# Start-up of the first FFN: modulation transpose straight out of PSUM, fold by partition quadrant, and a reordered RMS-norm launch with retuned warm-up matmuls

A Trainium2 kernel in Tile, reviewed for correctness before it was run.

## The reference

~~~python
import jax, jax.numpy as jnp
from jax import lax
import numpy as np
D_MODEL = 1024
BATCH = 1
SEQ = 256
DEPTH = 2
CTX_LEN = 256
GRID_W = 64
N_MOD = 9
D_FF = 2816
EPS = 1e-6
A_HEADS = 4
A_HEAD_DIM = 128
A_WIDTH = A_HEADS * A_HEAD_DIM
MLSTM_CHUNK = 128
CONV_W = 3
B_GROUPS = 4
B_GROUP_DIM = 128
B_WIDTH = B_GROUPS * B_GROUP_DIM
SGU_CHUNK = 128
EVEN_IN = 4 * A_WIDTH + 4 * A_HEADS + 2 * B_WIDTH
EVEN_MIX = A_WIDTH + B_WIDTH
C_HEADS = 16
C_KV_HEADS = 4
C_GROUP = C_HEADS // C_KV_HEADS
C_HEAD_DIM = 64
WINDOW = 128
ATTN_BLOCK = 128
ODD_QKV = (C_HEADS + 2 * C_KV_HEADS) * C_HEAD_DIM
ROPE_BASE = 10000.0
N_EVEN = (DEPTH + 1) // 2
N_ODD = DEPTH // 2
kernel_name = 'hybrid_mlstm_sgu_swa_dit_block'
f32 = jnp.float32
def _rms_norm(t):
    tf = t.astype(f32)
    return (tf * lax.rsqrt(jnp.mean(tf * tf, axis=-1, keepdims=True) + EPS)).astype(t.dtype)
def _modulation(s, w, b):
    m = s @ w + b
    return m.reshape(s.shape[0], N_MOD, 1, D_MODEL)
def _modulate(h, shift, scale):
    return _rms_norm(h) * (1.0 + scale) + shift
def _swiglu(h, w_in, w_out):
    g, u = jnp.split(h @ w_in, 2, axis=-1)
    return (jax.nn.silu(g) * u) @ w_out
def _axial_rope_tables(T):
    rows = T // GRID_W
    row, col = jnp.meshgrid(jnp.arange(rows), jnp.arange(GRID_W), indexing='ij')
    n_freq = C_HEAD_DIM // 4
    inv = ROPE_BASE ** (-jnp.arange(n_freq, dtype=f32) / n_freq)
    ang = jnp.concatenate([row.reshape(-1, 1).astype(f32) * inv,
                           col.reshape(-1, 1).astype(f32) * inv], axis=-1)
    return jnp.cos(ang), jnp.sin(ang)
def _apply_rope(t, cos, sin):
    x1, x2 = t[..., 0::2], t[..., 1::2]
    cs = cos[None, :, None, :].astype(t.dtype)
    sn = sin[None, :, None, :].astype(t.dtype)
    return jnp.stack([x1 * cs - x2 * sn, x1 * sn + x2 * cs], axis=-1).reshape(t.shape)
def _centred_depthwise_conv(x, w):
    C = x.shape[-1]
    return lax.conv_general_dilated(x, w[:, None, :].astype(x.dtype), window_strides=(1,),
                                    padding=[(CONV_W // 2, CONV_W // 2)],
                                    dimension_numbers=('NWC', 'WIO', 'NWC'),
                                    feature_group_count=C)
def _zero_state(B_):
    return (jnp.zeros((B_, A_HEADS, A_HEAD_DIM, A_HEAD_DIM), f32),
            jnp.zeros((B_, A_HEADS, A_HEAD_DIM), f32),
            jnp.zeros((B_, A_HEADS), f32))
def _mlstm_chunkwise(q, k, v, ig, lf, state):
    B_, H, T, d = q.shape
    L = MLSTM_CHUNK
    N = T // L
    q = q.reshape(B_, H, N, L, d)
    k = k.reshape(B_, H, N, L, d)
    v = v.reshape(B_, H, N, L, d)
    ig = ig.reshape(B_, H, N, L)
    b = jnp.cumsum(lf.reshape(B_, H, N, L), axis=-1)
    g = b[..., -1]
    a = g[..., None] - b + ig
    m_loc = jnp.max(a, axis=-1)
    w = jnp.exp(a - m_loc[..., None])
    C_loc = jnp.einsum('bhnl,bhnld,bhnle->bhnde', w, k, v)
    n_loc = jnp.einsum('bhnl,bhnld->bhnd', w, k)
    def step(carry, xs):
        C, n, m = carry
        g_j, m_loc_j, C_loc_j, n_loc_j = xs
        m_new = jnp.maximum(g_j + m, m_loc_j)
        dec = jnp.exp(g_j + m - m_new)
        add = jnp.exp(m_loc_j - m_new)
        C_new = dec[..., None, None] * C + add[..., None, None] * C_loc_j
        n_new = dec[..., None] * n + add[..., None] * n_loc_j
        return (C_new, n_new, m_new), (C, n, m)
    xs = (jnp.moveaxis(g, 2, 0), jnp.moveaxis(m_loc, 2, 0),
          jnp.moveaxis(C_loc, 2, 0), jnp.moveaxis(n_loc, 2, 0))
    final, (C_prev, n_prev, m_prev) = lax.scan(step, state, xs)
    C_prev = jnp.moveaxis(C_prev, 0, 2)
    n_prev = jnp.moveaxis(n_prev, 0, 2)
    m_prev = jnp.moveaxis(m_prev, 0, 2)
    e = b + m_prev[..., None]
    tril = jnp.tril(jnp.ones((L, L), dtype=bool))
    Dm = jnp.where(tril, b[..., :, None] - b[..., None, :] + ig[..., None, :], -jnp.inf)
    m_t = jnp.maximum(e, jnp.max(Dm, axis=-1))
    S = jnp.einsum('bhntd,bhnsd->bhnts', q, k) * jnp.exp(Dm - m_t[..., None])
    inter = jnp.exp(e - m_t)
    num = (jnp.einsum('bhnts,bhnse->bhnte', S, v)
           + inter[..., None] * jnp.einsum('bhntd,bhnde->bhnte', q, C_prev))
    den = jnp.sum(S, axis=-1) + inter * jnp.einsum('bhntd,bhnd->bhnt', q, n_prev)
    h = num / jnp.maximum(jnp.abs(den), jnp.exp(-m_t))[..., None]
    return h.reshape(B_, H, T, d), final
def _flip(ts):
    return tuple(jnp.flip(t, axis=2) for t in ts)
def _even_stream_inputs(n, w_in, conv_w, gate_b):
    B_, T, _ = n.shape
    p = n @ w_in
    qk, v, o, gates, uv = jnp.split(
        p, [2 * A_WIDTH, 3 * A_WIDTH, 4 * A_WIDTH, 4 * A_WIDTH + 4 * A_HEADS], axis=-1)
    q, k = jnp.split(jax.nn.silu(_centred_depthwise_conv(qk, conv_w)), 2, axis=-1)
    def heads(t):
        return t.reshape(B_, T, A_HEADS, A_HEAD_DIM).transpose(0, 2, 1, 3).astype(f32)
    q, k, v = heads(q), heads(k) * (A_HEAD_DIM ** -0.5), heads(v)
    gt = (gates.astype(f32) + gate_b.reshape(-1).astype(f32)).reshape(B_, T, 4, A_HEADS).transpose(2, 0, 3, 1)
    fwd = (gt[0], jax.nn.log_sigmoid(gt[1]))
    bwd = (gt[2], jax.nn.log_sigmoid(gt[3]))
    return (q, k, v), fwd, bwd, o, uv
def _spatial_gating(uv, norm_g, ws, sb):
    u, v = jnp.split(jax.nn.gelu(uv), 2, axis=-1)
    v = _rms_norm(v) * norm_g
    B_, T, _ = v.shape
    vb = v.reshape(B_, T // SGU_CHUNK, SGU_CHUNK, B_GROUPS, B_GROUP_DIM)
    mixed = jnp.einsum('gpq,bnqgc->bnpgc', ws, vb) + sb.T[:, :, None]
    return u * mixed.reshape(B_, T, B_WIDTH)
def _even_output(hsum, o, uv, mnorm, sgu_g, ws, sb, w_out):
    B_, H, T, d = hsum.shape
    hn = hsum * lax.rsqrt(jnp.mean(hsum * hsum, axis=-1, keepdims=True) + EPS) * mnorm[None, :, None, :].astype(f32)
    h_a = jax.nn.sigmoid(o) * hn.transpose(0, 2, 1, 3).reshape(B_, T, A_WIDTH).astype(o.dtype)
    h_b = _spatial_gating(uv, sgu_g, ws, sb)
    return jnp.concatenate([h_a, h_b], axis=-1) @ w_out
def _even_mixer(nx, nc, w_in, w_out, conv_w, gate_b, mnorm, sgu_g, ws, sb, need_ctx):
    qkv_c, fw_c, bw_c, o_c, uv_c = _even_stream_inputs(nc, w_in, conv_w, gate_b)
    qkv_x, fw_x, bw_x, o_x, uv_x = _even_stream_inputs(nx, w_in, conv_w, gate_b)
    zero = _zero_state(nx.shape[0])
    hc_f, st_f = _mlstm_chunkwise(*qkv_c, *fw_c, zero)
    hc_b, st_b = _mlstm_chunkwise(*_flip(qkv_c), *_flip(bw_c), zero)
    hx_f, _ = _mlstm_chunkwise(*qkv_x, *fw_x, st_f)
    hx_b, _ = _mlstm_chunkwise(*_flip(qkv_x), *_flip(bw_x), st_b)
    yx = _even_output(hx_f + jnp.flip(hx_b, axis=2), o_x, uv_x, mnorm, sgu_g, ws, sb, w_out)
    yc = None
    if need_ctx:
        yc = _even_output(hc_f + jnp.flip(hc_b, axis=2), o_c, uv_c, mnorm, sgu_g, ws, sb, w_out)
    return yx, yc
def _softmax_with_sink(sink, *scores):
    ref = scores[0]
    s0 = jnp.broadcast_to(sink[None, :, :, None, None].astype(f32), ref.shape[:-1] + (1,))
    p = jax.nn.softmax(jnp.concatenate([s0] + [s.astype(f32) for s in scores], axis=-1), axis=-1)
    parts = []
    off = 1
    for s in scores:
        parts.append(p[..., off:off + s.shape[-1]])
        off += s.shape[-1]
    return parts
def _window_attention(q, k, v, kc, vc, sink):
    B_, T, _, _ = q.shape
    nb = T // ATTN_BLOCK
    scale = C_HEAD_DIM ** -0.5
    qb = (q * scale).reshape(B_, nb, ATTN_BLOCK, C_KV_HEADS, C_GROUP, C_HEAD_DIM).transpose(1, 0, 2, 3, 4, 5)
    pad = ((0, 0), (ATTN_BLOCK, ATTN_BLOCK), (0, 0), (0, 0))
    kp, vp = jnp.pad(k, pad), jnp.pad(v, pad)
    offs = jnp.arange(ATTN_BLOCK)
    band_offs = jnp.arange(3 * ATTN_BLOCK) - ATTN_BLOCK
    def block(args):
        qj, j = args
        start = j * ATTN_BLOCK
        kj = lax.dynamic_slice_in_dim(kp, start, 3 * ATTN_BLOCK, axis=1)
        vj = lax.dynamic_slice_in_dim(vp, start, 3 * ATTN_BLOCK, axis=1)
        qpos = start + offs
        kpos = start + band_offs
        valid = (jnp.abs(qpos[:, None] - kpos[None, :]) <= WINDOW) & (kpos[None, :] >= 0) & (kpos[None, :] < T)
        s_band = jnp.where(valid, jnp.einsum('bqhgd,bkhd->bhgqk', qj, kj).astype(f32), -jnp.inf)
        s_ctx = jnp.einsum('bqhgd,bkhd->bhgqk', qj, kc)
        p_ctx, p_band = _softmax_with_sink(sink, s_ctx, s_band)
        return (jnp.einsum('bhgqk,bkhd->bqhgd', p_ctx.astype(vc.dtype), vc)
                + jnp.einsum('bhgqk,bkhd->bqhgd', p_band.astype(vj.dtype), vj))
    out = lax.map(block, (qb, jnp.arange(nb)))
    return out.transpose(1, 0, 2, 3, 4, 5).reshape(B_, T, C_HEADS * C_HEAD_DIM)
def _context_attention(qc, kc, vc, sink):
    B_, Tc = qc.shape[:2]
    q = (qc * (C_HEAD_DIM ** -0.5)).reshape(B_, Tc, C_KV_HEADS, C_GROUP, C_HEAD_DIM)
    (p,) = _softmax_with_sink(sink, jnp.einsum('bqhgd,bkhd->bhgqk', q, kc))
    return jnp.einsum('bhgqk,bkhd->bqhgd', p.astype(vc.dtype), vc).reshape(B_, Tc, C_HEADS * C_HEAD_DIM)
def _odd_mixer(nx, nc, w_qkv, w_out, sink, cos, sin, need_ctx):
    B_, T, _ = nx.shape
    Tc = nc.shape[1]
    qdim = C_HEADS * C_HEAD_DIM
    kvdim = C_KV_HEADS * C_HEAD_DIM
    q, k, v = jnp.split(nx @ w_qkv, [qdim, qdim + kvdim], axis=-1)
    q = _apply_rope(q.reshape(B_, T, C_HEADS, C_HEAD_DIM), cos, sin)
    k = _apply_rope(k.reshape(B_, T, C_KV_HEADS, C_HEAD_DIM), cos, sin)
    v = v.reshape(B_, T, C_KV_HEADS, C_HEAD_DIM)
    kc, vc = jnp.split(nc @ w_qkv[:, qdim:], 2, axis=-1)
    kc = kc.reshape(B_, Tc, C_KV_HEADS, C_HEAD_DIM)
    vc = vc.reshape(B_, Tc, C_KV_HEADS, C_HEAD_DIM)
    sink = sink.reshape(C_KV_HEADS, C_GROUP)
    yx = _window_attention(q, k, v, kc, vc, sink) @ w_out
    yc = None
    if need_ctx:
        qc = (nc @ w_qkv[:, :qdim]).reshape(B_, Tc, C_HEADS, C_HEAD_DIM)
        yc = _context_attention(qc, kc, vc, sink) @ w_out
    return yx, yc
def setup_inputs(seed: int = 0) -> dict:
    key = jax.random.key(seed)
    ks = jax.random.split(key, 20)
    D = D_MODEL
    def nrm(k, shape, scale):
        return jax.random.normal(k, shape, jnp.float32) * scale
    is_forget = jnp.array([0.0, 1.0, 0.0, 1.0], jnp.float32)[:, None]
    forget_lin = jnp.linspace(3.0, 6.0, A_HEADS, dtype=jnp.float32)[None, :]
    return {
        'x': nrm(ks[0], (BATCH, SEQ, D), 1.0),
        'c': nrm(ks[1], (BATCH, D), 1.0),
        'ctx': nrm(ks[2], (BATCH, CTX_LEN, D), 1.0),
        'c_ctx': nrm(ks[3], (D,), 1.0),
        'ada_w': nrm(ks[4], (DEPTH, D, N_MOD * D), 0.5 * D ** -0.5),
        'ada_b': nrm(ks[5], (DEPTH, N_MOD * D), 0.02),
        'ffn_w_in': nrm(ks[6], (DEPTH, 2, D, 2 * D_FF), D ** -0.5),
        'ffn_w_out': nrm(ks[7], (DEPTH, 2, D_FF, D), D_FF ** -0.5),
        'even_w_in': nrm(ks[8], (N_EVEN, D, EVEN_IN), D ** -0.5),
        'even_w_out': nrm(ks[9], (N_EVEN, EVEN_MIX, D), EVEN_MIX ** -0.5),
        'mlstm_conv': nrm(ks[10], (N_EVEN, CONV_W, 2 * A_WIDTH), CONV_W ** -0.5),
        'mlstm_gate_b': is_forget * forget_lin + nrm(ks[11], (N_EVEN, 4, A_HEADS), 0.1),
        'mlstm_norm': 1.0 + nrm(ks[12], (N_EVEN, A_HEADS, A_HEAD_DIM), 0.05),
        'sgu_norm': 1.0 + nrm(ks[13], (N_EVEN, B_WIDTH), 0.05),
        'sgu_ws': nrm(ks[14], (N_EVEN, B_GROUPS, SGU_CHUNK, SGU_CHUNK), SGU_CHUNK ** -0.5),
        'sgu_b': 1.0 + nrm(ks[15], (N_EVEN, B_GROUPS, SGU_CHUNK), 0.1),
        'odd_w_qkv': nrm(ks[16], (N_ODD, D, ODD_QKV), D ** -0.5),
        'odd_w_out': nrm(ks[17], (N_ODD, C_HEADS * C_HEAD_DIM, D), (C_HEADS * C_HEAD_DIM) ** -0.5),
        'attn_sink': nrm(ks[18], (N_ODD, C_HEADS), 0.5),
        'final_norm': 1.0 + nrm(ks[19], (D,), 0.05),
    }
def reference(x, c, ctx, c_ctx, ada_w, ada_b, ffn_w_in, ffn_w_out, even_w_in, even_w_out,
              mlstm_conv, mlstm_gate_b, mlstm_norm, sgu_norm, sgu_ws, sgu_b,
              odd_w_qkv, odd_w_out, attn_sink, final_norm):
    cos, sin = _axial_rope_tables(x.shape[1])
    sc = jax.nn.silu(c)
    scc = jax.nn.silu(c_ctx)[None]
    h, hc = x, ctx
    for layer in range(DEPTH):
        last = layer == DEPTH - 1
        mod = _modulation(sc, ada_w[layer], ada_b[layer])
        modc = _modulation(scc, ada_w[layer], ada_b[layer])
        h = h + 0.5 * mod[:, 2] * _swiglu(_modulate(h, mod[:, 0], mod[:, 1]),
                                          ffn_w_in[layer, 0], ffn_w_out[layer, 0])
        hc = hc + 0.5 * modc[:, 2] * _swiglu(_modulate(hc, modc[:, 0], modc[:, 1]),
                                             ffn_w_in[layer, 0], ffn_w_out[layer, 0])
        nx = _modulate(h, mod[:, 3], mod[:, 4])
        nc = _modulate(hc, modc[:, 3], modc[:, 4])
        if layer % 2 == 0:
            e = layer // 2
            yx, yc = _even_mixer(nx, nc, even_w_in[e], even_w_out[e], mlstm_conv[e], mlstm_gate_b[e],
                                 mlstm_norm[e], sgu_norm[e], sgu_ws[e], sgu_b[e], not last)
        else:
            o = layer // 2
            yx, yc = _odd_mixer(nx, nc, odd_w_qkv[o], odd_w_out[o], attn_sink[o], cos, sin, not last)
        h = h + mod[:, 5] * yx
        h = h + 0.5 * mod[:, 8] * _swiglu(_modulate(h, mod[:, 6], mod[:, 7]),
                                          ffn_w_in[layer, 1], ffn_w_out[layer, 1])
        if not last:
            hc = hc + modc[:, 5] * yc
            hc = hc + 0.5 * modc[:, 8] * _swiglu(_modulate(hc, modc[:, 6], modc[:, 7]),
                                                 ffn_w_in[layer, 1], ffn_w_out[layer, 1])
    return _rms_norm(h) * final_norm
_drawn_inputs = setup_inputs
def setup_inputs(seed=0):
    import zlib
    import numpy as np
    out = dict(_drawn_inputs(seed))
    spreads = {}
    factors = {'mlstm_norm': 8.0, 'sgu_norm': 7.518, 'sgu_b': 3.764, 'attn_sink': 40.877}
    for name, (base, spread) in spreads.items():
        noise = np.random.default_rng([zlib.crc32(name.encode()), seed]).standard_normal(out[name].shape)
        drawn = base * np.exp(spread * noise) if base else spread * noise
        out[name] = __import__('jax').numpy.asarray(drawn.astype(out[name].dtype))
    for name, factor in factors.items():
        out[name] = (out[name] * factor).astype(out[name].dtype)
    return out
~~~

## The kernel before

This version passed the check below.

Parts that the change does not touch are left out, as marked.

~~~python
from contextlib import ExitStack
import numpy as np
import concourse.bass as bass
import concourse.tile as tile
from concourse import mybir
from concourse._compat import with_exitstack
F32 = mybir.dt.float32
F32R = mybir.dt.float32r
BF16 = mybir.dt.bfloat16
AF = mybir.ActivationFunctionType
ALU = mybir.AluOpType
AX = mybir.AxisListType
PSUM = bass.MemoryType.PSUM
D = 1024
DFF = 2816
EPS = 1e-6
KT = 8
NEG = -1e30
NOPS = 6
UNOPS = 6
HEAT = (27, 2, 4, 3, 1, 1)
PARTS = ((0, 8), (8, 16), (16, 22))
RAW = 3
XRAW = 3
RING = 5
FWD = tuple(range(8))
STARTS = {
    "e": ((("eg",), ("eqk", 0), ("eqk", 4), ("eqk", 1)), FWD),
    "eo": (tuple(("eo", m) for m in range(4)), (4, 5, 6, 7, 0, 1, 2, 3)),
    "o": ((("ok", 0), ("ok", 1), ("ov", 0), ("ov", 1)), FWD),
    "oo": (tuple(("oo", m) for m in range(4)), FWD),
}
for _l in range(2):
    for _i in range(2):
        STARTS[f"f{_l}{_i}"] = (tuple(("wi", _l, _i, s, f) for f in range(2) for s in range(2)), FWD)
def make_units():
# ... lines 37 to 39 left out
    def ffn(l, i):
        start(f"f{l}{i}")
        for p, (a, b) in enumerate(PARTS):
            for f in range(max(a, 2), b):
                units.append(("wi", l, i, 0, f))
# ... lines 45 to 63 left out
UNITS = make_units()
INDEX = {u: i for i, u in enumerate(UNITS)}
def unit_cols(u):
    return 768 if u[0] == "wo" and u[3] == 2 else 1024
def make_ada():
# ... lines 69 to 71 left out
    def spread(l, i, items):
        spans = []
        for u, n in INDEX.items():
            if u[:3] == ("wi", l, i):
                spans.extend([n] * 4)
            if u[:3] == ("wo", l, i) and u[3] < 2:
                spans.extend([n] * 2)
        for n, it in enumerate(items):
            out.append(("v", tuple(spans[min(16 * n + 8 * p, len(spans) - 1)] for p in range(2))) + it)
    spread(0, 0, halves(0, 2, 4, 3, 5, 7, 6))
# ... lines 82 to 84 left out
ADA = make_ada()
def make_groups():
    items = []
    for n, (mode, pos, _, _, _, width) in enumerate(ADA):
        for p in range(width // 256):
            at = n - 10 if mode == "s" else pos[p] + 2.5
# ... lines 91 to 103 left out
GROUPS, WFLAT = make_groups()
NEXT = {t: INDEX["st", n, 0] + 3.5 if n else len(UNITS) for t, n in
# ... lines 106 to 111 left out
LAST = [last(k, v) for k, v, _, _ in GROUPS]
C_ID, C_FOLD, C_N = 0, 128, 256
L_MF, L_MB, L_COS, L_SIN, L_SWP, L_N = 0, 128, 256, 512, 768, 896
S_C, S_AB, S_GB, S_CV, S_SB, S_SK, S_FN, S_N = 0, 16, 160, 161, 185, 189, 205, 213
M_WS, M_SG, M_MN, M_N = 0, 512, 1024, 1536
class Trunk:
    def __init__(self, ctx, tc, a):
        self.tc, self.nc, self.a, self.ctx = tc, tc.nc, a, ctx
        self.V, self.S, self.G, self.M = tc.nc.vector, tc.nc.scalar, tc.nc.gpsimd, tc.nc.tensor
        self.cp = ctx.enter_context(tc.tile_pool(name="cp", bufs=1))
        self.ring = ctx.enter_context(tc.tile_pool(name="ring", bufs=RING))
        self.tp = ctx.enter_context(tc.tile_pool(name="tp", bufs=5))
        self.pp = ctx.enter_context(tc.tile_pool(name="pp", bufs=8, space=PSUM))
# ... lines 125 to 131 left out
        self.where = {}
        for g, (k, v, _, _) in enumerate(GROUPS):
            if k == "u":
                c = 0
# ... lines 136 to 143 left out
        self.w = {}
        self.pe = [n for n, it in enumerate(ADA) if it[0] != "v"]
        self.ve = [(n, p) for n, it in enumerate(ADA) if it[0] == "v" for p in range(2)]
        self.vops = []
        self.lit = False
# ... lines 149 to 157 left out
    def tmp(self, name, dt=F32, cols=512):
        return self.tp.tile([128, cols], dt, tag="t", name=name)
    def small(self, name, cols=4):
        return self.tp.tile([128, cols], F32, tag="s", name=name, bufs=8)
    def bank(self, name="bank"):
        return self.pp.tile([128, 512], F32, tag="p", name=name)
    def pump(self):
        while self.dma_ptr < len(GROUPS):
# ... lines 166 to 176 left out
            t = pool.tile([128, 2048], F32, tag=tag, name=tag, bufs=n)
# ... lines 178 to 187 left out
    def widen(self, tag):
        self.extra = self.xs.enter_context(self.tc.tile_pool(name="x" + tag, bufs=1))
        self.limit = NEXT[tag]
        self.pump()
    def narrow(self):
        if self.extra is None:
            return
        while self.live[1]:
            assert self.half or self.prep_ptr < self.done_ptr + RING and self.prep()
            self.prep_lo()
        self.xs.close()
        self.extra = None
    def prep_lo(self):
        if self.half is None:
            return
        i, src, n, g = self.half
        self.half = None
        hi, lo = self.w[i]
        self.V.tensor_tensor(lo[:, :n], src, hi[:, :n].bitcast(F32), ALU.subtract)
        self.used(g)
    def prep(self):
# ... lines 209 to 212 left out
        if g not in self.raw:
            self.prep_lo()
            if g not in self.raw:
                return False
        n = unit_cols(UNITS[i])
        src = self.raw[g][:, c:c + n]
        hi = self.ring.tile([128, 1024], F32R, tag="wh", name="wh")
        lo = self.ring.tile([128, 1024], F32R, tag="wl", name="wl")
        self.S.copy(hi[:, :n], src)
        self.w[i] = (hi, lo)
        self.prep_ptr += 1
        self.prep_lo()
        self.half = (i, src, n, g)
        return True
    def weight(self, u):
        i = INDEX[u]
        while self.prep_ptr <= i:
            assert self.prep(), (u, self.dma_ptr, self.where[i])
        if self.half and self.half[0] == i:
            self.prep_lo()
        return self.w[i]
    def done(self, u, ahead=True):
        i = INDEX[u]
        assert i == self.done_ptr, (u, i, self.done_ptr)
# ... lines 237 to 241 left out
        if self.prep_ptr == len(UNITS):
            self.prep_lo()
    def sub(self):
        self.subs += 1
# ... lines 246 to 266 left out
    def vload(self, n, p, g):
# ... lines 268 to 270 left out
        def step(x, s):
            k = c0 // 128 + 2 * p + x
            self.V.tensor_tensor_reduce(
                self.dump, raw[:, 1024 * x:1024 * x + 1024], self.cb[:, s], 0.5 if j in (2, 8) else 1.0,
                self.AB[:, l, j, k:k + 1], ALU.mult, ALU.add, self.MOD[l, j][:, k, s:s + 1])
            if x == s == 1:
                self.used(g)
                if p == 1:
                    self.folded.add((l, j, c0))
                    if j % 3 == 1:
                        t = self.MOD[l, j][:, c0 // 128:c0 // 128 + 4, ss[0]:2]
                        self.V.tensor_scalar(t, t, 1.0, None, ALU.add)
        self.vops.extend(lambda x=x, s=s: step(x, s) for x in range(2) for s in ss)
    def vectors(self, pool):
        self.lit = False
        self.cb = pool.tile([128, 2, D], F32, name="cb")
        self.G.dma_start(self.cb, self.a["cond"].unsqueeze(0).to_broadcast([128, 2, D]))
        self.dump = self.tp.tile([128, D], BF16, tag="ada1", name="dump", bufs=2)
    def silu(self):
        for s in range(2):
            self.S.activation(self.cb[:, s], self.cb[:, s], AF.Silu)
        self.lit = True
    def later(self, *fns):
        for i, fn in enumerate(fns):
            self.soon.append((self.subs + 1 + i, fn))
        self.soon.sort(key=lambda t: t[0])
# ... lines 297 to 300 left out
    def flush(self):
        while self.soon:
            self.soon.pop(0)[1]()
    def ada(self):
        n = self.pe.pop(0)
        _, _, l, j, c0, w = ADA[n]
        ps = self.bank("pada")
        for r in range(w // 256):
            g = self.where["a", n, r][0]
            while g not in self.raw:
                assert self.prep_ptr < self.done_ptr + RING and self.prep()
            raw = self.raw[g]
            kn = 2048 // w
            for x in range(kn):
                k = kn * r + x
                q = k % 4
                self.M.matmul(ps[32 * q:32 * q + 32, 0:w], lhsT=self.SC[:, k, :],
                              rhs=raw[:, w * x:w * x + w], start=k < 4, stop=k >= 4, skip_group_check=True)
            self.used(g)
        self.posts.append((l, j, c0, w, ps))
    def post(self):
        while self.posts and len(self.folds) < 2:
            l, j, c0, w, ps = self.posts.pop(0)
            t0 = self.tmp("ada0")
            self.S.copy(t0[:, 0:w], ps[:, 0:w])
            t1 = self.tp.tile([128, 512], F32, tag="ada1", name="ada1", bufs=2)
            self.V.transpose(t1[:, 0:w], t0[:, 0:w])
            self.folds.append((l, j, c0, w, t1))
    def fold(self, most=9):
        for _ in range(min(most, len(self.folds))):
            l, j, c0, w, t1 = self.folds.pop(0)
            ps = self.bank("pfold")
            self.folded.add((l, j, c0))
            self.M.matmul(ps[:, 0:w // 16], lhsT=self.C[:, C_FOLD:C_FOLD + 128],
                          rhs=t1[:, 0:w].rearrange("p (c s) -> p c s", s=32)[:, :, 0:2], start=True, stop=True)
            v = ps[:, 0:w // 16].rearrange("p (t q s) -> p q t s", q=4, s=2)
            mod = self.MOD[l, j]
            ks = slice(c0 // 128, (c0 + w) // 128)
            for q in range(4):
                r = slice(32 * q, 32 * q + 32)
                self.V.scalar_tensor_tensor(
                    mod[r, ks, :], v[r, q], 0.5 if j in (2, 8) else 1.0,
                    self.AB[r, l, j, ks].unsqueeze(2).to_broadcast([32, w // 128, 2]),
                    ALU.mult, ALU.add)
    def mm3(self, ps, wh, wl, xh, xl, start, stop):
        self.M.matmul(ps, lhsT=wh, rhs=xh, start=start, stop=False)
        self.M.matmul(ps, lhsT=wh, rhs=xl, start=False, stop=False)
        self.M.matmul(ps, lhsT=wl, rhs=xh, start=False, stop=stop)
    def unit(self, u, ps, lo, hi, kn=KT, src=None):
        wh, wl = self.weight(u)
        xh, xl = src or self.X
        for kt in range(kn):
            c = slice(128 * kt, 128 * kt + 128)
            self.mm3(ps, wh[:, c], wl[:, c], xh[kt][:, lo:hi], xl[kt][:, lo:hi], kt == 0, kt == kn - 1)
            if kt % 2:
                self.sub()
    def start(self, *args, **kw):
        pss = [self.bank() for _ in range(4)]
        for _ in self.steps(pss, *args, **kw):
            self.sub()
        return pss
    def steps(self, pss, tag, spans, src=None, mid=None, first=False):
        order = STARTS[tag][1]
        xh, xl = src or self.X
        for n in range(KT // 2):
            u = ("st", tag, n)
            w = self.weight(u)
            for b, (x, wi, xi) in enumerate(((0, 0, 0), (0, 1, 0), (1, 0, 0), (1, 1, 0), (0, 0, 1), (1, 0, 1))):
                kt = order[2 * n + x]
                for i, (lo, hi) in enumerate(spans):
                    c = 512 * x + 128 * i
                    self.M.matmul(pss[i][:, 0:hi - lo], lhsT=w[wi][:, c:c + 128], rhs=(xh, xl)[xi][kt][:, lo:hi],
# ... lines 373 to 379 left out
        while self.prep_ptr < self.done_ptr + RING - 1 and self.prep():
            pass
    def heat(self, n):
        ps = self.bank("heat")
        for _ in range(n):
            self.M.matmul(ps[:, 0:128], lhsT=self.ONE, rhs=self.ONE, start=True, stop=True)
    def setup(self):
        nc, a, V, S = self.nc, self.a, self.V, self.S
        cp = self.cp
        self.SM = cp.tile([128, S_N], F32, name="SM")
        self.C = cp.tile([128, C_N], F32, name="C")
        self.A = [None] * KT
        self.SS = cp.tile([128, 512], F32, name="SS")
        self.AX = cp.tile([128, KT, 256], F32, name="AX")
        self.SC = cp.tile([128, KT, 32], F32, name="SC")
        self.ONE = cp.tile([128, 128], F32, name="ONE")
        self.NHF = cp.tile([128, 4], F32, name="NHF")
        self.IDB = cp.tile([128, 128], BF16, name="IDB")
        self.MKB = cp.tile([128, 2, 128], BF16, name="MKB")
        mods = cp.tile([128, 18, KT, 2], F32, name="mods")
        self.H = cp.tile([128, KT, 512], F32, name="H")
        self.NH = cp.tile([128, KT, 512], F32R, tag="NH", name="NH")
        self.X = [[self.NH[:, k] for k in range(KT)], [None] * KT]
        self.MOD = {(l, j): mods[:, 9 * l + j] for l in range(2) for j in range(9)}
        nc.sync.dma_start(self.SM, a["small"])
        xv = a["xt"].rearrange("(k p) t -> p k t", p=128)
# ... lines 406 to 412 left out
        S.activation(self.SC[:, :, 0:2], self.SM[:, S_C:S_C + 16].rearrange("p (k s) -> p k s", s=2), AF.Silu)
        self.AB = self.SM[:, S_AB:S_AB + 144].rearrange("p (l j t) -> p l j t", l=2, j=9)
        V.tensor_scalar(self.AB[:, 0, 1, :], self.AB[:, 0, 1, :], 1.0, None, ALU.add)
        V.tensor_scalar(self.AB[:, :, 2::6, :], self.AB[:, :, 2::6, :], 0.5, None, ALU.mult)
        self.ID = self.C[:, C_ID:C_ID + 128]
        self.heat(HEAT[0])
        for k in range(KT):
            self.add_squares()
            self.square(k, 0, 512)
        V.tensor_copy(self.IDB, self.ID)
    def masks(self):
        t = self.tmp("mk")
        self.G.dma_start(t[:, 0:256], self.a["late"][:, L_MF:L_MF + 256])
        self.G.tensor_copy(self.MKB, t[:, 0:256].rearrange("p (d s) -> p d s", d=2))
    def square(self, m, lo, hi):
        t = self.SS if m == 0 else self.tmp("sq")
        self.S.activation(t[:, lo:hi], self.H[:, m, lo:hi], AF.Square)
        self.SQ = t
        if m:
            self.adds.append((t, lo, hi))
    def add_squares(self):
        for t, lo, hi in self.adds:
            self.V.tensor_tensor(self.SS[:, lo:hi], self.SS[:, lo:hi], t[:, lo:hi], ALU.add)
        self.adds = []
    def rstd(self):
        V, M = self.V, self.M
        self.adds = []
        ms, r = self.small("ms"), self.small("r")
        for n, src in enumerate((self.SQ, self.SS)):
            ps = self.bank("pss")
            for t in range(4):
                M.matmul(ps[:, t:t + 1], lhsT=src[:, 128 * t:128 * t + 128], rhs=self.ONE[:, 0:1], start=True, stop=True)
            self.heat(HEAT[4 + n])
            if n:
                V.scalar_tensor_tensor(ms, ps[:, 0:4], 1.0 / D, ms, ALU.mult, ALU.add)
            else:
                V.tensor_scalar(ms, ps[:, 0:4], 1.0 / D, EPS, ALU.mult, ALU.add)
        self.G.tensor_tensor(r, ms, self.NHF, ALU.pow)
        self.ada()
        self.post()
        self.heat(HEAT[1])
        R = self.bank("pR")
        for t in range(4):
            M.matmul(R[:, 128 * t:128 * t + 128], lhsT=r[:, t:t + 1].to_broadcast([128, 128]), rhs=self.ID, start=True, stop=True)
        return R
    def low(self, k):
        t = self.X[1][k] = self.cp.tile([128, 512], F32R, tag=f"NL{k}", name="NL")
        return t
    def prescale(self, m, lo, hi):
        l, _, jc = self.next
        sc = self.MOD[l, jc]
        assert (l, jc, 0) in self.folded and (l, jc, 512) in self.folded, (l, jc)
        for s in range(lo // 256, hi // 256):
            if s:
                t = self.AX[:, m]
            else:
                t = self.A[m] = self.cp.tile([128, 512], F32, tag=f"NL{m}", name="A")
            self.S.activation(t[:, 0:256], self.H[:, m, 256 * s:256 * s + 256], AF.Copy, scale=sc[:, m, s:s + 1])
    def defer(self, m):
        l, js, jc = self.next
        assert all((l, j, c) in self.folded for j in (js, jc) for c in (0, 512)), self.next
        c, b = self.MOD[l, jc][:, m, 1:2], self.MOD[l, js][:, :, 1:2].to_broadcast([128, KT, 2])
        x, y = slice(256, 512), slice(254, 256)
        hi, lo = self.NH[:, m], self.low(m)
        if m == 0:
            self.S.copy(self.NH[:, :, y], b)
        self.S.activation(hi[:, x], self.H[:, m, x], AF.Copy, scale=c)
        V = self.V
        def rest():
            V.tensor_tensor(lo[:, y], b[:, m], hi[:, y].bitcast(F32), ALU.subtract)
            V.scalar_tensor_tensor(lo[:, x], self.H[:, m, x], c, hi[:, x].bitcast(F32), ALU.mult, ALU.subtract)
        return rest
    def launch(self, l, js, jc):
        V, S = self.V, self.S
        sh, sc = self.MOD[l, js], self.MOD[l, jc]
        self.R = self.rstd()
        def plain(*ks):
            for k in ks:
                t = self.A[k] = self.cp.tile([128, 512], F32, tag=f"NL{k}", name="A")
                V.tensor_tensor(t, self.H[:, k], self.R, ALU.mult)
        def emit(*ks, lo=None):
            us = {}
            for k in ks:
                u = us[k] = self.tmp("nt")
                for s in range(2):
                    q = slice(256 * s, 256 * s + 256)
                    S.activation(self.NH[:, k, q], self.A[k][:, q], AF.Identity, scale=sc[:, k, s:s + 1], bias=sh[:, k, s:s + 1])
                if lo:
                    lo()
                for s in range(2):
                    q = slice(256 * s, 256 * s + 256)
                    V.tensor_scalar(u[:, q], self.A[k][:, q], sc[:, k, s:s + 1], sh[:, k, s:s + 1], ALU.mult, ALU.add)
            for k in ks:
                V.tensor_tensor(self.low(k), us[k], self.NH[:, k].bitcast(F32), ALU.subtract)
        def mid(n, b, i):
            if n == 3:
                return
            if i == 3 and b in (0, 2):
                self.ada()
                self.post()
            if i == 3 and b == 0:
                self.prep()
                self.prep_lo()
            if i == 0 and b in (3, 4):
                self.fold(1)
            if i == 0 and b == 4:
                emit(2 * n + 2, 2 * n + 3)
                if n < 2:
                    plain(2 * n + 4, 2 * n + 5)
        plain(0, 1)
        self.fold(1)
        self.ada()
        self.post()
        self.prep()
        self.heat(HEAT[2])
        self.fold(1)
        self.heat(HEAT[3])
        emit(0, 1, lo=self.prep_lo)
        plain(2, 3)
        return mid
    def gated(self, ps, m, gate, lo, hi):
        for c in range(lo, hi, 256):
            q = slice(c, c + 256)
            self.V.scalar_tensor_tensor(self.H[:, m, q], ps[:, c - lo:c - lo + 256], gate[:, m, c // 256:c // 256 + 1],
                                        self.H[:, m, q], ALU.mult, ALU.add)
    def moments(self, s):
        ps = self.bank("pss")
        ms, r = self.small("ms"), self.small("r")
        for x in range(2):
            t = 2 * s + x
            srcs = (self.SS, self.SQ) if s else (self.SS,)
            for n, src in enumerate(srcs):
                self.M.matmul(ps[:, x:x + 1], lhsT=src[:, 128 * t:128 * t + 128], rhs=self.ONE[:, 0:1], start=n == 0, stop=n == len(srcs) - 1)
        self.V.tensor_scalar(ms[:, 0:2], ps[:, 0:2], 1.0 / D, EPS, ALU.mult, ALU.add)
        self.G.tensor_tensor(r[:, 0:2], ms[:, 0:2], self.NHF[:, 0:2], ALU.pow)
        self.r = r
    def broadcast(self, s):
        R = self.rs[s] = self.bank("pR")
        for x in range(2):
            self.M.matmul(R[:, 128 * x:128 * x + 128], lhsT=self.r[:, x:x + 1].to_broadcast([128, 128]), rhs=self.ID, start=True, stop=True)
    def emit(self, s, *ks):
        l, js, jc = self.cur
        assert all((l, j, c) in self.folded for j in (js, jc) for c in (0, 512)), self.cur
        V, S = self.V, self.S
        sh = self.MOD[l, js]
        q = slice(256 * s, 256 * s + 256)
        us = {}
        for k in ks:
            u = us[k] = self.tmp("nt")
            V.tensor_tensor(u[:, 0:256], self.AX[:, k] if s else self.A[k][:, 0:256], self.rs[s][:, 0:256], ALU.mult)
            S.activation(self.NH[:, k, q], u[:, 0:256], AF.Identity, bias=sh[:, k, s:s + 1])
        for k in ks:
            lo = self.X[1][k] if s else self.low(k)
            V.scalar_tensor_tensor(lo[:, q], us[k][:, 0:256], sh[:, k, s:s + 1], self.NH[:, k, q].bitcast(F32), ALU.add, ALU.subtract)
    def split_tail(self, units, kn, src, gate):
        self.cur = self.next
        for s in range(2):
            lo, hi = 256 * s, 256 * s + 256
            for n, (m, u) in enumerate(units):
                ps = self.bank()
                self.unit(u, ps[:, 0:256], lo, hi, kn=kn, src=src)
# ... lines 574 to 577 left out
                if s:
                    if n == 0:
                        self.moments(0)
                    if n == 1:
                        self.broadcast(0)
                        self.emit(0, 0, 1)
                    self.done(u, n < 3)
            if not s:
                self.add_squares()
        self.adds = []
        self.emit(0, 2, 3)
    def split_start(self, tag, fm=4):
        pss = [self.bank() for _ in range(4)]
        xh, xl = self.X
        for s in range(2):
            for n in range(4):
                u = ("st", tag, n)
                w = self.weight(u)
                if s == 0 and 0 < n < 3:
                    self.emit(0, 2 * n + 2, 2 * n + 3)
                    if n == 1:
                        self.prep()
                elif s == 0 and n == 3:
                    self.emit(1, 0, 1)
                elif s and n < 2:
                    for x in ((1, 2), (3,))[n]:
                        self.emit(1, 2 * x, 2 * x + 1)
                for b, (x, wi, xi) in enumerate(((0, 0, 0), (0, 1, 0), (1, 0, 0), (1, 1, 0), (0, 0, 1), (1, 0, 1))):
                    kt = 2 * n + x
                    v = (xh, xl)[xi][kt]
# ... lines 608 to 626 left out
    def ffn(self, l, i, c0, js, jc, jg):
        V, S = self.V, self.S
        gate = self.MOD[l, jg]
        first, split = (l, i) == (0, 0), c0 == 0 and (l, i) != (0, 0)
        mid = self.launch(l, js, jc) if first else None
# ... lines 632 to 635 left out
        with self.tc.tile_pool(name=f"ffn{l}{i}", bufs=1) as fp:
            HH = fp.tile([128, 8, n], F32R, name="HH")
            HL = fp.tile([128, 8, n], F32R, name="HL")
# ... lines 639 to 647 left out
            else:
                self.adds = []
                pss = [self.bank() for _ in range(4)]
                for e, _ in enumerate(self.steps(pss, tag, [(c1, 512)] * 4)):
# ... lines 652 to 654 left out
                    if e == 7:
                        self.broadcast(1)
                        R = fp.tile([128, 256], F32, name="R")
                        S.copy(R, self.rs[1][:, 0:256])
            ready = dict(zip(STARTS[tag][0], pss))
            if mid:
                self.masks()
# ... lines 662 to 668 left out
            def done(u):
                if u not in ready:
                    self.done(u)
            for p, (fa, fb) in enumerate(PARTS):
                self.vrate = 1.0
                for f in range(fa, fb):
# ... lines 675 to 677 left out
                    pg = proj(ug)
                    sg = self.tmp("sg")
                    if c0:
                        bg, bu = self.small("bg", 1), self.small("bu", 1)
                        V.tensor_copy(bg, pg[:, 0:1])
                        V.tensor_tensor(sg[:, 0:n], pg[:, 2:2 + n], R, ALU.mult)
                        S.activation(sg[:, 0:n], sg[:, 0:n], AF.Silu, bias=bg)
                    else:
                        S.activation(sg, pg, AF.Silu)
                    done(ug)
                    pu = proj(uu)
                    hd = self.tmp("hd")
                    if c0:
                        V.tensor_copy(bu, pu[:, 0:1])
                        V.tensor_tensor(hd[:, 0:n], pu[:, 2:2 + n], R, ALU.mult)
                        V.scalar_tensor_tensor(hd[:, 0:n], hd[:, 0:n], bu, sg[:, 0:n], ALU.add, ALU.mult)
                    else:
                        V.tensor_tensor(hd, sg, pu, ALU.mult)
                    S.copy(HH[:, f - fa], hd[:, 0:n])
                    V.tensor_tensor(HL[:, f - fa], hd[:, 0:n], HH[:, f - fa].bitcast(F32), ALU.subtract)
                    done(uu)
                self.vrate = 0.5 if p < 2 else 0.0
# ... lines 700 to 715 left out
    def even(self):
# ... lines 717 to 719 left out
        with self.tc.tile_pool(name="ev", bufs=1) as ep, ExitStack() as xs:
            MX = ep.tile([128, M_N], F32, name="MX")
            G.dma_start(MX, self.a["mix"])
            V1 = ep.tile([128, 4, 4, 129], F32, name="V1")
            V.memset(V1[:, :, :, 128:129], 1.0)
            U = ep.tile([128, 4, 512], F32, name="U")
            HA = ep.tile([128, 4, 512], F32, name="HA")
            NUH = ep.tile([36, 512], F32R, name="NUH")
            NUL = ep.tile([36, 512], F32R, name="NUL")
            COL = {k: ep.tile([128, 4, 36], F32, name="col" + k) for k in "AXWI"}
            DEC = ep.tile([128, 2, 4, 4], F32, name="DEC")
            CV = self.SM[:, S_CV:S_CV + 24].rearrange("p (i w) -> p i w", w=3)
            C0 = 0.25 * 128.0 ** -0.5
            qk = {}
            xp = xs.enter_context(self.tc.tile_pool(name="em", bufs=1))
            def rows_load(ps):
                IG = ep.tile([128, 512], F32, tag="NM", name="IG")
                Z = ep.tile([128, 512], F32, tag="UG", name="Z")
# ... lines 738 to 745 left out
                put(Z, 0, lambda o, x, c: V.tensor_scalar(o, x, c, None, ALU.add))
                return IG, Z, lambda: put(IG, 64, lambda o, x, c: S.activation(o, x, AF.Identity, bias=c))
            def rows(IG, Z, load):
                r = slice(0, 36)
# ... lines 750 to 758 left out
                def softplus():
                    e = st["e"] = xp.tile([128, 768], F32, tag="kw", name="re")[:, 0:512]
                    V.scalar_tensor_tensor(e[r], Z[r], -1.0, Z[r], ALU.mult, ALU.min)
                    S.activation(e[r], e[r], AF.Exp)
                    S.activation(e[r], e[r], AF.Ln, bias=self.ONE[r, 0:1])
                    load()
                def scans():
                    e = st["e"]
                    V.scalar_tensor_tensor(Z[r], Z[r], 0.0, e[r], ALU.min, ALU.subtract)
                    b = xp.tile([128, 512], F32, tag="E", name="rb", bufs=2)
                    for c in range(4):
                        q = slice(128 * c, 128 * c + 128)
                        V.tensor_tensor_scan(b[r, q], self.ONE[r, 0:128], Z[r, q], 0.0, ALU.mult, ALU.add)
                    A = xp.tile([128, 512], F32, tag="E", name="rA", bufs=2)
                    V.tensor_tensor(A[r], IG[r], b[r], ALU.subtract)
                    u = xp.tile([128, 512], F32, tag="ktk", name="ru")
                    MP = self.small("MP")
                    DL = self.small("DL")
                    V.memset(MP[r, 0:1], 0.0)
                    for c in range(4):
                        q = slice(128 * c, 128 * c + 128)
                        last = slice(128 * c + 127, 128 * c + 128)
                        V.tensor_tensor_scan(u[r, q], self.ONE[r, 0:128], A[r, q], 0.0 if c == 0 else MP[r, c:c + 1], ALU.mult, ALU.max)
                        V.tensor_tensor(DL[r, c:c + 1], MP[r, c:c + 1], u[r, last], ALU.subtract)
                        if c < 3:
                            V.tensor_tensor(MP[r, c + 1:c + 2], b[r, last], u[r, last], ALU.add)
                    st.update(b=b, A=A, u=u, MP=MP, DL=DL)
                def forms():
                    b, A, u, MP = (st[k] for k in ("b", "A", "u", "MP"))
                    AN, XM, WA, IR = (U[:, k] for k in range(4))
                    natural(AN, lambda o, p, w: V.tensor_copy(o, w(A[p])))
                    natural(XM, lambda o, p, w: V.scalar_tensor_tensor(o, w(u[p]), -1.0, w(b[p]), ALU.mult, ALU.subtract))
                    for c in range(4):
                        last = slice(128 * c + 127, 128 * c + 128)
                        chunked(WA, c, lambda o, p, q: V.tensor_scalar(o, A[p, q], u[p, last], None, ALU.subtract))
                        chunked(IR, c, lambda o, p, q: V.tensor_scalar(o, u[p, q], -1.0, MP[p, c:c + 1], ALU.mult, ALU.add))
                    DR = self.small("DR", 32)
# ... lines 796 to 800 left out
                def columns():
                    for pair, fns in ((("AN", "XM"), ("A", "X")), (("WA", "IR"), ("W", "I"))):
                        ps = self.bank("pcol")
                        for n, k in enumerate(pair):
                            for c in range(4):
                                o = 144 * n + 36 * c
                                M.transpose(ps[:, o:o + 36], st[k][r, 128 * c:128 * c + 128], self.ID[r, 0:36])
                        if "W" in fns:
                            M.matmul(ps[:, 288:320], lhsT=self.ONE[r, 0:128], rhs=st["DR"][r, 0:32], start=True, stop=True)
                            S.activation(DEC, ps[:, 288:320].rearrange("p (d h c) -> p d h c", d=2, h=4), AF.Exp)
                        for n, k in enumerate(fns):
                            S.activation(COL[k], ps[:, 144 * n:144 * n + 144].rearrange("p (c x) -> p c x", c=4),
                                         AF.Copy if k == "A" else AF.Exp)
                    nat = self.tmp("nat")
                    u = st["u"]
                    natural(nat, lambda o, p, w: V.tensor_scalar(o, w(u[p]), -1.0, None, ALU.mult))
                    S.copy(NUH, nat[r])
                    V.tensor_tensor(NUL, nat[r], NUH.bitcast(F32), ALU.subtract)
                return [softplus, scans, forms, columns]
            def conv(i, ps):
                y = self.tmp("cy")
                ths = []
                yv = y.rearrange("p (s t) -> p s t", s=2)
# ... lines 824 to 830 left out
                def silu():
                    t = xp.tile([128, 512], F32, tag="q" if i < 4 else "k", name="qk", bufs=3)
# ... lines 833 to 835 left out
            def head(h):
                st = {}
                chunks = ((0, 1, 2, 3), (1, 0, 3, 2))
                def scores():
                    Q, K = st["qk"] = qk.pop(h), qk.pop(4 + h)
# ... lines 841 to 848 left out
                    KTK = st["K"] = xp.tile([128, 512], F32, tag="ktk", name="ktk")
                    S.copy(KTK, pT)
                def weights():
                    kw = st["kw"] = xp.tile([128, 2, 3, 128], F32, tag="kw", name="kw")
                    for d in range(2):
                        r = 32 * d + h
                        OH = st["OH", d] = xp.tile([36, 128], F32R, tag="oh", name="oh", bufs=2)
# ... lines 856 to 859 left out
                def decay(d):
                    r = 32 * d + h
                    OH = st["OH", d]
# ... lines 863 to 869 left out
                    E = st["E", d] = xp.tile([128, 512], F32, tag="E", name="E", bufs=2)
# ... lines 871 to 873 left out
                    CS = st["C", d] = xp.tile([128, 3, 129], F32, tag="CS", name="CS", bufs=2)
# ... lines 875 to 878 left out
                def output(d):
                    r = 32 * d + h
                    chunk = chunks[d]
                    E, CS = st["E", d], st["C", d]
                    NM = ep.tile([128, 4, 129], F32, tag="NM", name="NM")
                    Q = st["qk"][0]
# ... lines 885 to 917 left out
            def hnorm(t):
# ... lines 919 to 921 left out
                def stats():
                    V.tensor_reduce(ms, sq.rearrange("p (h d) -> p h d", h=4), AX.X, ALU.add)
                    V.tensor_scalar(ms, ms, 1.0 / 128, EPS, ALU.mult, ALU.add)
                    G.tensor_tensor(r, ms, self.NHF, ALU.pow)
                def scale():
                    hv = HA[:, t].rearrange("p (h d) -> p h d", h=4)
                    V.tensor_tensor(hv, hv, r.unsqueeze(2).to_broadcast([128, 4, 128]), ALU.mult)
# ... lines 929 to 938 left out
            def sgu_gate(t, ps):
# ... lines 940 to 945 left out
                def stats():
                    V.tensor_scalar(ms[:, 0:1], ms[:, 0:1], 1.0 / 512, EPS, ALU.mult, ALU.add)
                    G.tensor_tensor(r[:, 0:1], ms[:, 0:1], self.NHF[:, 0:1], ALU.pow)
                def scale():
                    V.scalar_tensor_tensor(g, g, r[:, 0:1], MX[:, M_SG:M_SG + 512], ALU.mult, ALU.mult)
                self.later(inner, square, stats, scale)
            def sgu_mix(t, ps):
# ... lines 953 to 956 left out
                UG = ep.tile([128, 512], F32, tag="UG", name="UG")
# ... lines 958 to 1027 left out
            F = []
            HAT = {(0, 2): 1, (0, 5): 2, (1, 1): 3}
            def to_u(t):
                if not F:
                    self.drain()
                    xs.close()
                    fp = xs.enter_context(self.tc.tile_pool(name="ef", bufs=1))
                    fp.tile([128, 136], F32, name="gap")
                    F.extend(fp.tile([128, 4, 512], F32R, name="F" + x) for x in ("h", "u", "l"))
# ... lines 1037 to 1055 left out
    def odd(self):
        nc, V, S, G, M = self.nc, self.V, self.S, self.G, self.M
        self.narrow()
        with self.tc.tile_pool(name="od", bufs=1) as op:
            TR = op.tile([128, 640], F32, name="TR")
            G.dma_start(TR, self.a["late"][:, L_COS:L_COS + 640])
            COS, SIN, SWP = TR[:, 0:256], TR[:, 256:512], TR[:, 512:640]
            KF = [op.tile([128, 512], F32, tag="P", name="KF", bufs=5) for _ in range(2)]
            KH = op.tile([128, 2, 512], F32R, name="KH")
            KL = op.tile([128, 2, 512], F32R, name="KL")
            VT = op.tile([128, 4, 256], F32, name="VT")
            OH = op.tile([128, KT, 256], F32R, name="OH")
            OL = op.tile([128, KT, 256], F32R, name="OL")
            os = [[t[:, k] for k in range(KT)] for t in (OH, OL)]
            SK = self.SM[:, S_SK:S_SK + 16]
            NSK = op.tile([128, 16], F32, name="NSK")
            V.tensor_scalar(NSK, SK, -1.0, None, ALU.mult)
            Q, ST, PT, P = {}, {}, {}, {}
# ... lines 1074 to 1083 left out
            def q_load(T, ps):
                t = raws[T] = op.tile([128, 256], F32, tag="qr", name="qr", bufs=2)
                S.copy(t, ps[:, 0:256])
            def q_rope(T, stage):
                t = raws.pop(T)
                rope(t, swap(t), t)
                q = Q[T] = op.tile([128, 2, 256], F32R, tag="q", name="q", bufs=3)
# ... lines 1091 to 1111 left out
            def scores(T, t):
                if t == 0:
                    ST[T] = op.tile([128, 5, 4], F32, tag="st", name="st", bufs=4)
# ... lines 1115 to 1128 left out
                def exp(half):
                    i = 2 * half + t
                    p = P[T, half, t] = op.tile([128, 512], F32, tag="P", name="P", bufs=5)
                    S.activation(p, pss[half], AF.Exp, scale=0.125, bias=st[:, 1, i:i + 1], accum_out=st[:, 2, i:i + 1])
                self.later(lambda: (exp(0), exp(1)))
            def transposes(T, half, t):
                if t == 0:
                    PT[T, half] = op.tile([128, 4, 256], F32, tag="PT", name="PT", bufs=4)
# ... lines 1137 to 1171 left out
            LAG = 4
            PIECES = {p + (p >= 8): p for p in range(24)}
            EARLY = range(31, 36)
# ... lines 1175 to 1224 left out
    def weigh(self, m):
        t = self.A[m] = self.cp.tile([128, 512], F32, tag=f"NL{m}", name="A")
        self.S.activation(t[:, 256:512], self.H[:, m, 256:512], AF.Copy, scale=self.SM[:, S_FN + m:S_FN + m + 1])
    def final(self):
        V, S, M = self.V, self.S, self.M
        self.adds = []
        Y = [[self.bank() for _ in range(2)] for _ in range(2)]
        y = self.cp.tile([128, 2, D], F32, tag="NH", name="y")
# ... lines 1233 to 1275 left out
def unit_block(u, w):
    k = u[0]
    def colblk(m, rows):
        return m.reshape(rows, 128, -1).transpose(1, 0, 2)
    if k == "st":
# ... lines 1281 to 1373 left out
def kernel(**inputs):
# ... lines 1375 to 1379 left out
    a = {k: nc.dram_tensor(k, v.shape, F32, kind="ExternalInput").ap() for k, v in arrays.items()}
    a["y"] = nc.dram_tensor("y", (256, D), F32, kind="ExternalOutput").ap()
# ... lines 1382 to 1386 left out
~~~

## The change

The change shortens the chain before the first FFN's matmuls. The adaLN partial sums are transposed on VectorE directly out of PSUM, without a ScalarE copy first. The fold writes each 32-partition quadrant with its own small matmul, so one vector instruction finishes the modulation where four did before. In `rstd` and `launch`, folds and modulation matmuls are issued earlier, the first two rounded activations are split between ScalarE and VectorE, and the warm-up counts in `HEAT` are retuned.

~~~diff
--- before.py
+++ after.py
@@ -17,9 +17,9 @@
 KT = 8
 NEG = -1e30
 NOPS = 6
 UNOPS = 6
-HEAT = (27, 2, 4, 3, 1, 1)
+HEAT = (34, 5, 5, 3)
 PARTS = ((0, 8), (8, 16), (16, 22))
 RAW = 3
 XRAW = 3
 RING = 5
@@ -320,29 +320,26 @@
         self.posts.append((l, j, c0, w, ps))
     def post(self):
         while self.posts and len(self.folds) < 2:
             l, j, c0, w, ps = self.posts.pop(0)
-            t0 = self.tmp("ada0")
-            self.S.copy(t0[:, 0:w], ps[:, 0:w])
             t1 = self.tp.tile([128, 512], F32, tag="ada1", name="ada1", bufs=2)
-            self.V.transpose(t1[:, 0:w], t0[:, 0:w])
+            self.V.transpose(t1[:, 0:w], ps[:, 0:w])
             self.folds.append((l, j, c0, w, t1))
     def fold(self, most=9):
         for _ in range(min(most, len(self.folds))):
             l, j, c0, w, t1 = self.folds.pop(0)
             ps = self.bank("pfold")
+            n = w // 128
             self.folded.add((l, j, c0))
-            self.M.matmul(ps[:, 0:w // 16], lhsT=self.C[:, C_FOLD:C_FOLD + 128],
-                          rhs=t1[:, 0:w].rearrange("p (c s) -> p c s", s=32)[:, :, 0:2], start=True, stop=True)
-            v = ps[:, 0:w // 16].rearrange("p (t q s) -> p q t s", q=4, s=2)
-            mod = self.MOD[l, j]
-            ks = slice(c0 // 128, (c0 + w) // 128)
+            rows = t1[:, 0:w].rearrange("p (t q s) -> p q t s", q=4, s=32)
             for q in range(4):
                 r = slice(32 * q, 32 * q + 32)
-                self.V.scalar_tensor_tensor(
-                    mod[r, ks, :], v[r, q], 0.5 if j in (2, 8) else 1.0,
-                    self.AB[r, l, j, ks].unsqueeze(2).to_broadcast([32, w // 128, 2]),
-                    ALU.mult, ALU.add)
+                self.M.matmul(ps[r, 0:2 * n], lhsT=self.C[:, C_FOLD:C_FOLD + 32],
+                              rhs=rows[:, q, :, 0:2], start=True, stop=True, skip_group_check=True)
+            ks = slice(c0 // 128, (c0 + w) // 128)
+            self.V.scalar_tensor_tensor(
+                self.MOD[l, j][:, ks, :], ps[:, 0:2 * n].rearrange("p (t s) -> p t s", s=2), 0.5 if j in (2, 8) else 1.0,
+                self.AB[:, l, j, ks].unsqueeze(2).to_broadcast([128, n, 2]), ALU.mult, ALU.add)
     def mm3(self, ps, wh, wl, xh, xl, start, stop):
         self.M.matmul(ps, lhsT=wh, rhs=xh, start=start, stop=False)
         self.M.matmul(ps, lhsT=wh, rhs=xl, start=False, stop=False)
         self.M.matmul(ps, lhsT=wl, rhs=xh, start=False, stop=stop)
@@ -437,24 +434,22 @@
     def rstd(self):
         V, M = self.V, self.M
         self.adds = []
         ms, r = self.small("ms"), self.small("r")
-        for n, src in enumerate((self.SQ, self.SS)):
-            ps = self.bank("pss")
+        pss = [self.bank("pss") for _ in range(2)]
+        for ps, src in zip(pss, (self.SQ, self.SS)):
             for t in range(4):
                 M.matmul(ps[:, t:t + 1], lhsT=src[:, 128 * t:128 * t + 128], rhs=self.ONE[:, 0:1], start=True, stop=True)
-            self.heat(HEAT[4 + n])
-            if n:
-                V.scalar_tensor_tensor(ms, ps[:, 0:4], 1.0 / D, ms, ALU.mult, ALU.add)
-            else:
-                V.tensor_scalar(ms, ps[:, 0:4], 1.0 / D, EPS, ALU.mult, ALU.add)
+        V.tensor_scalar(ms, pss[0][:, 0:4], 1.0 / D, EPS, ALU.mult, ALU.add)
+        V.scalar_tensor_tensor(ms, pss[1][:, 0:4], 1.0 / D, ms, ALU.mult, ALU.add)
         self.G.tensor_tensor(r, ms, self.NHF, ALU.pow)
         self.ada()
         self.post()
         self.heat(HEAT[1])
         R = self.bank("pR")
         for t in range(4):
             M.matmul(R[:, 128 * t:128 * t + 128], lhsT=r[:, t:t + 1].to_broadcast([128, 128]), rhs=self.ID, start=True, stop=True)
+        self.fold(1)
         return R
     def low(self, k):
         t = self.X[1][k] = self.cp.tile([128, 512], F32R, tag=f"NL{k}", name="NL")
         return t
@@ -489,17 +484,15 @@
         def plain(*ks):
             for k in ks:
                 t = self.A[k] = self.cp.tile([128, 512], F32, tag=f"NL{k}", name="A")
                 V.tensor_tensor(t, self.H[:, k], self.R, ALU.mult)
-        def emit(*ks, lo=None):
+        def emit(*ks):
             us = {}
             for k in ks:
                 u = us[k] = self.tmp("nt")
                 for s in range(2):
                     q = slice(256 * s, 256 * s + 256)
                     S.activation(self.NH[:, k, q], self.A[k][:, q], AF.Identity, scale=sc[:, k, s:s + 1], bias=sh[:, k, s:s + 1])
-                if lo:
-                    lo()
                 for s in range(2):
                     q = slice(256 * s, 256 * s + 256)
                     V.tensor_scalar(u[:, q], self.A[k][:, q], sc[:, k, s:s + 1], sh[:, k, s:s + 1], ALU.mult, ALU.add)
             for k in ks:
@@ -518,17 +511,25 @@
             if i == 0 and b == 4:
                 emit(2 * n + 2, 2 * n + 3)
                 if n < 2:
                     plain(2 * n + 4, 2 * n + 5)
+        self.ada()
         plain(0, 1)
-        self.fold(1)
-        self.ada()
         self.post()
         self.prep()
         self.heat(HEAT[2])
         self.fold(1)
         self.heat(HEAT[3])
-        emit(0, 1, lo=self.prep_lo)
+        for k in (0, 1):
+            S.activation(self.NH[:, k, 0:256], self.A[k][:, 0:256], AF.Identity, scale=sc[:, k, 0:1], bias=sh[:, k, 0:1])
+            V.tensor_scalar(self.NH[:, k, 256:512], self.A[k][:, 256:512], sc[:, k, 1:2], sh[:, k, 1:2], ALU.mult, ALU.add)
+        self.prep_lo()
+        for k in (0, 1):
+            u = self.tmp("nt")
+            for s in range(2):
+                q = slice(256 * s, 256 * s + 256)
+                V.tensor_scalar(u[:, q], self.A[k][:, q], sc[:, k, s:s + 1], sh[:, k, s:s + 1], ALU.mult, ALU.add)
+            V.tensor_tensor(self.low(k), u, self.NH[:, k].bitcast(F32), ALU.subtract)
         plain(2, 3)
         return mid
     def gated(self, ps, m, gate, lo, hi):
         for c in range(lo, hi, 256):
~~~

## The check

The check is the build for the chip, then a run in the instruction-level simulator with its race detector on. The run must end, and the outputs must be finite and agree with the reference within bounds. The ways it can end:

A. it passes
B. a data race: two accesses to the same memory (SBUF, PSUM or DRAM) that nothing orders, a PSUM bank conflict among them
C. a semaphore race: a wait that different increments can meet, or an increment or clear that is not ordered with a wait and can change what the wait sees
D. deadlock or hang: instructions wait on each other for ever, whether the build finds the cycle, the simulator stops, or the run times out
E. NaN or inf turns up in an output or on the way
F. wrong values: finite, but they differ from the reference by more than the check allows
G. a read of memory that was never written or still holds another tile's data, or an access out of bounds
H. the build refuses the kernel: no space, an operand or instruction that the hardware rules do not allow, or a check of the builder such as low-precision accumulation
I. the chip stops the program with an error

## The review, before the run

**Fold algebra (highest risk).** `ada` leaves partial sums in `ps[32q+s, col]`. The 32x32 block transpose gives `t1[32q'+i, 32c+s] = ps[32q'+s, 32c+i]`.

The new `rows` view splits a column as `128t + 32q + s`. Matmul `q` therefore writes `ps[32q+i, 2t+s]`, the sum over `q'` of the partials for column `128t+32q+i`. That column is partition `32q+i` of block `t`, the same element the old `v[r, q]` selected.

The fold matrix is now used only through `C_FOLD:C_FOLD + 32`. The old code read output rows `32q+i` for every `q` and needed the same sum over partitions congruent to `i`, so its four 32-column blocks must be equal. The first block suffices.

**Shapes.** With `w` = 256, `n` = 2 and `rows[:, q, :, 0:2]` is [128, 2, 2] against `ps[r, 0:4]`. With `w` = 512 the count is 8. The old matmul also paired a flat output with a 3-D moving operand. The final `scalar_tensor_tensor` has [128, n, 2] for all three tensors, and only one of its inputs is in PSUM.

**PSUM bits in the fold.** Four `start=True, stop=True` matmuls go to four quadrants of one bank. The Trainium skill's PSUM page puts the zero region at bank by written quadrant, and clearing touches bits, not data. Nothing accumulates here, so all 128 partitions of `0:2*n` hold data when VectorE reads them. `ada` already writes 32-row slices at 0, 32, 64 and 96.

**Transpose from PSUM.** `self.V.transpose(t1[:, 0:w], ps[:, 0:w])` is fp32 to fp32, and VectorE may read PSUM. All four quadrants and all `w` columns were written by `ada`, and the old ScalarE copy read the same region. What remains is whether the builder accepts a PSUM source for this instruction; nothing shown forbids it.

**Order of ada, post and fold.** Old: ada, post, fold, ada, post, fold. New: the same sequence, with the first fold at the end of `rstd` and the second `ada` ahead of `plain(0, 1)`. The calls that move `prep_ptr` and the DMA pump keep their order. Both folds precede the first use of `sc` and `sh`, so Tile sees the writes to `MOD` first.

**Slots.**
- Banks up to the first FFN start: heat, two `pss`, `pada`, heat, `R`, `pfold`, `pada`, heat, `pfold`, heat. Only `R` stays live beyond its neighbours.
- In `mid`: `R`, four start banks, and short-lived `pada` and `pfold` banks. A ninth tile waits on an instruction that comes earlier in the code, such as a transpose.
- A `pada` bank is now held until its `ada1` slot is free. `len(self.folds) < 2` matches `bufs=2`, and each earlier fold precedes the next post.
- `dump` shares `ada1`, but `make_groups` distinguishes only "s" from the rest, and the "s" work finishes in this launch.
- Tag "t" loses the `ada0` tiles, so its pressure falls.

**Slot reuse of `NL{k}`.** `low(k)` takes over the slot of `A[k]`. The ScalarE activation, the VectorE hi write and both `u` halves read `A[k]` before `low(k)` is first written. No later access to `A[0]` or `A[1]` follows.

**`NH` written by two engines.** ScalarE writes columns 0:256 and VectorE writes 256:512, so the writes are disjoint. The subtraction and the matmuls read them afterwards under Tile's dependencies.

**Numerics.** VectorE already writes F32R tiles, such as `lo` in `prep_lo`. The new hi half is rounded by its F32R output, and `u - hi` is taken from the stored value, so hi plus lo still represents `u`. If that write did not round, only the ctx/x half for two k-blocks would lose precision.

**`prep_lo`.** It was called twice with the second call empty; now it is called once. `self.half` is drained either way.

**`rstd` statistics.** Both `pss` banks are filled, then `ms` is set from `pss[0]` and accumulated from `pss[1]`. The arithmetic is the same.

**`HEAT`.** The indices used are 0 to 3 and the tuple has four entries. The only visible use of 4 and 5 is removed.

Least trust: the transpose out of PSUM, then the `tensor_scalar` into F32R.

A 0.91, B 0.01, C 0.005, D 0.02, E 0.005, F 0.02, G 0.01, H 0.015, I 0.005

Forecast: A

## The result

The version passed the check. It also gave the right result on a Trainium2 chip.

## Which parts matter

Each of these was run through the same check:

- the change without its part at lines 21 to 21 (from `HEAT = (27, 2, 4, 3, 1, 1)`) of the kernel before: passed the check
- the change without its part at lines 324 to 344 (from `t0 = self.tmp("ada0")`) of the kernel before: passed the check
- the change without its part at lines 441 to 449 (from `for n, src in enumerate((self.SQ, self.SS)):`) of the kernel before: was refused by the build ("IndexError: tuple index out of range /   line 1261, in <lambda>: ("f00", (0, 3, 4), lambda: self.ffn(0, 0, 0, 0, 1, 2)), /   line 635, in ffn: mid = self.launch(l, js, jc) if first else None")

## Why

**The new fold computes the same element as the old one.** `ada` puts partial sums at `ps[32q'+s, col]`. `self.V.transpose(t1[:, 0:w], ps[:, 0:w])` works in 32x32 blocks, so `t1[32q'+i, 32c+s]` is `ps[32q'+s, 32c+i]`. The view `"p (t q s) -> p q t s"` with `q=4, s=32` sets `c = 4t+q`. Matmul `q` then leaves the sum over `q'` for column `128t+32q+i` at `ps[32q+i, 2t+s]`, which is partition `32q+i` of block `t` in `MOD`.

The old `v[r, q]` took the same element from a result four times as wide. It needed the same partition sum in each of the four 32-column blocks of the fold matrix, and the old version passed. The first block, `C_FOLD:C_FOLD + 32`, is therefore enough. A view ordered `(q t s)` would have put columns on the wrong partitions and given finite wrong values (not run).

**Four matmuls may share one bank.** Each writes `ps[r, 0:2 * n]` in its own quadrant with `start=True`. The Trainium skill's PSUM page states that such a matmul clears status bits over the written quadrants of the bank, never data, and that groups in different quadrants are independent. Nothing is accumulated across the four. All 128 partitions are written before the single `scalar_tensor_tensor` reads them, and Tile orders that read after the matmuls. Omitting one quadrant would have left the read on unwritten bytes (not run).

**The PSUM source of the transpose is accepted.** Input and output are both fp32, and the instruction has a single PSUM input. The `pada` bank is now held until the transpose has run, rather than until a ScalarE copy. Among the tiles that `post` makes (`dump` shares the tag and is not covered by this), its wait for an `ada1` slot is bounded: `len(self.folds) < 2` matches `bufs=2`, and a fold that frees a slot stands earlier in code than the post that needs it.

**The launch order still writes before it reads.** `rstd` now ends with `self.fold(1)`. `launch` then runs `ada`, `post` and a second `fold(1)` before any use of `sc` or `sh`. The hi halves of `NH` for k = 0 and 1 are written to disjoint columns, 0:256 by ScalarE and 256:512 by VectorE. The low part is `u` minus the stored hi value, so the pair still represents `u`. Every read of `A[k]` precedes `self.low(k)`, which takes over its `NL{k}` slot.

**What the partial runs show.** The version with the old `post` and `fold` passed, so the new launch order does not depend on the new fold. The version with the old `HEAT` tuple passed, so the longer tuple does no harm and the new counts are not needed for correctness. With the old `rstd` loop kept, the build stopped with "IndexError: tuple index out of range". That loop uses `HEAT[4 + n]` and the new tuple has four entries, so the shorter tuple needs the rewritten loop; the run with the old tuple shows that the rewritten loop does not need the shorter tuple.

**What is not settled.** The transpose from PSUM and the quadrant fold were removed only together. The rewritten activations in `launch` and the moved `ada` and `fold` calls were never removed separately. The lines that build the fold matrix, and part of those that plan the modulation work, are left out. No run shows whether the change is faster.

## On a chip

A simulator pass alone would leave open whether the chip treats a block transpose read from PSUM, and a VectorE write to an F32R tile, as the simulator does. Here the reported chip run gave the right result, so neither made the result wrong for the inputs of that run. That rests on the result; nothing shown measures speed or repeated runs.

## The review in hindsight

The forecast of A was right. The deciding step was the fold algebra. The review followed one column index through the transpose and the new view to partition `32q+i` of block `t`, then used the old `v[r, q]` to show that one 32-column block of the fold matrix suffices. The quadrant argument closed another risk.

Its remark that "The only visible use of 4 and 5 is removed" is borne out by two results: the old loop with the new tuple was refused for its index, and the whole change built, so no other use that the build reaches was left.

Its least trusted place, the transpose out of PSUM, held in the simulator and on the chip.

One line claims more than the printed code supports: "the "s" work finishes in this launch". The lines of `make_ada` that would show it are left out, so the sharing of the `ada1` tag by `dump` was not closed by a line of code. It should have been marked open.

## What to carry to other kernels

When a reduction over partition groups is split into one matmul per quadrant, follow one element's index through the old and new views, and check that every quadrant is written before one instruction reads all 128 partitions. Matmuls with `start=True` in different quadrants of one bank do not disturb each other, as the Trainium skill's PSUM page states. When a tuple of tuning constants is shortened, search for computed indices such as `HEAT[4 + n]`: keeping the old loop with the new tuple stopped the build here.
